# A change to a kernel

A Trainium2 kernel in Tile. Each change is traced through the code before it is run; then its result is given, and at the end why.

## The inputs

From the reference program:

~~~python
D_MODEL = 1024
BATCH = 1
SEQ = 256
DEPTH = 2
DEC_BATCH = 1
DEC_SEQ = 1024
PAST_LEN = 512
GRID_W = 64
D_MIX = 2 * D_MODEL
A_INNER = D_MIX // 2
A_HEAD_DIM = 64
A_HEADS = A_INNER // A_HEAD_DIM
A_GROUPS = 4
A_HPG = A_HEADS // A_GROUPS
A_D_STATE = 128
A_GN = A_GROUPS * A_D_STATE
A_CONV = 4
A_CONV_CH = A_INNER + 2 * A_GN
A_CHUNK = 128
A_IN = A_INNER + A_CONV_CH + 2 * A_HEADS
B_CH = D_MIX // 2
B_CONV = 31
B_IN = 3 * B_CH
L0_IN = A_IN + B_IN
L0_OUT = A_INNER + B_CH
C_WIDTH = D_MIX
C_GROUPS = 16
C_GROUP_DIM = C_WIDTH // C_GROUPS
C_CHUNK = 128
L1_IN = 3 * C_WIDTH
ALPHA = (2 * DEPTH) ** 0.25
BETA = (8 * DEPTH) ** -0.25
LN_EPS = 1e-5
RMS_EPS = 1e-5
POS_BASE = 10000.0
kernel_name = "hybrid_ssd_conformer_gmlp_diffusion_step"
_first_inputs = setup_inputs
_narrow_inputs = setup_inputs
~~~

The reference program's inputs, by name, type and shape:

~~~text
x_prompt: float32 [1, 256, 1024]
x_sample: float32 [1, 1024, 1024]
state_ssd_fwd_l0: float32 [1, 16, 64, 128]
state_ssd_bwd_l0: float32 [1, 16, 64, 128]
c: float32 [1, 1024]
c_ctx: float32 [1024]
ada_w_l0: float32 [1024, 3072]
ada_b_l0: float32 [3072]
w_in_l0: float32 [1024, 6176]
a_conv_w_l0: float32 [4, 2048]
a_conv_b_l0: float32 [2048]
a_dt_bias_f_l0: float32 [16]
a_dt_bias_b_l0: float32 [16]
a_log_f_l0: float32 [16]
a_log_b_l0: float32 [16]
a_d_l0: float32 [16]
a_norm_w_l0: float32 [1024]
b_conv_w_l0: float32 [31, 1024]
b_conv_b_l0: float32 [1024]
b_ln_g_l0: float32 [1024]
b_ln_b_l0: float32 [1024]
w_out_l0: float32 [2048, 1024]
ln_g_l0: float32 [1024]
ln_b_l0: float32 [1024]
ada_w_l1: float32 [1024, 3072]
ada_b_l1: float32 [3072]
w_in_l1: float32 [1024, 6144]
c_ln_g_l1: float32 [2048]
c_ln_b_l1: float32 [2048]
c_ws_l1: float32 [16, 128, 128]
c_bs_l1: float32 [16, 128]
w_out_l1: float32 [2048, 1024]
ln_g_l1: float32 [1024]
ln_b_l1: float32 [1024]
~~~

## The kernel

This version passes the check below. Parts that the changes do not touch are left out, as marked.

~~~python
from contextlib import ExitStack
import concourse.bass as bass
import concourse.tile as tile
from concourse import mybir
F32 = mybir.dt.float32
F32R = mybir.dt.float32r
AF = mybir.ActivationFunctionType
ALU = mybir.AluOpType
MULT, ADD, SUB, MAX, MIN, POW = ALU.mult, ALU.add, ALU.subtract, ALU.max, ALU.min, ALU.pow
ALPHA = 4.0 ** 0.25
EPS = 1e-5
NT = 10
POOL_TAPS = 12
COLS = {}
_o = 0
for _n, _w in [("ident", 128), ("trif", 128), ("trib", 128), ("cond", 16), ("sel", 2),
               ("cw4", 64), ("cb4", 16), ("normw", 8),
               ("cw31", 248), ("cb31", 8), ("blng", 8), ("blnb", 8), ("lng0", 8), ("lnb0", 8)]:
    COLS[_n] = (_o, _w)
    _o += _w
NCOLS = _o
NROWS = 80
class Steps:
    def __init__(self):
        self.q = []
        self.fill = []
        self.post = []
        self.after = []
        self.tot = self.w = self.p = 0.0
    def begin(self, steps, main_time):
        self.flush()
        self.q = list(steps)
        self.q.reverse()
        self.tot = sum(w for w, _ in steps)
        self.w = self.p = 0.0
        self.main = main_time
    def tick(self, dt, go=True):
        self.p += dt
        self.post = [(n - 1, f) for n, f in self.post]
        while self.post and self.post[0][0] <= 0:
            self.post.pop(0)[1]()
        if self.fill:
            self.fill.pop(0)()
        lim = self.tot * min(1.0, self.p / self.main) + 1e-9
        while go and self.q and self.w + self.q[-1][0] <= lim:
            w, fn = self.q.pop()
            self.w += w
            fn()
        q, self.after = self.after, []
# ... lines 50 to 54 left out
    def later(self, fn, n=1):
        self.post.append((n, fn))
    def settle(self):
        while self.after:
            self.after.pop(0)[1]()
        while self.post:
            self.post.pop(0)[1]()
    def drain(self):
        while self.fill:
            self.fill.pop(0)()
    def flush(self):
        while self.q:
            self.q.pop()[1]()
def build(tc, I, O):
    nc = tc.nc
    V, S, G, PE, SP = nc.vector, nc.scalar, nc.gpsimd, nc.tensor, nc.sync
    with ExitStack() as ctx:
        sb = ctx.enter_context(tc.tile_pool(name="sb", bufs=1))
        pp = ctx.enter_context(tc.tile_pool(name="pp", bufs=1, space=bass.MemoryType.PSUM))
        dr = ctx.enter_context(tc.tile_pool(name="dr", bufs=1, space=bass.MemoryType.DRAM))
        Rh = sb.tile([128, NT, 8, 128], F32R, name="Rh")
        Rl = sb.tile([128, NT, 8, 128], F32R, name="Rl")
        WS = 1056
        Wr = sb.tile([128, 6, WS], F32R, name="Wr")
        C4 = sb.tile([128, 8, 4], F32R, name="C4")
        NF = 16096
        F = sb.tile([128, NF], F32, name="F")
        XW = 10240
        PS = [pp.tile([128, 512], F32, name=f"ps{i}") for i in range(8)]
        def dram(name, shape):
            return O[name] if name in O else dr.tile(shape, F32, name=name)
# ... lines 86 to 97 left out
        fo = [0]
        def falloc(n, at=None):
            if at is not None:
                return F[:, at:at + n]
            a = F[:, fo[0]:fo[0] + n]
            fo[0] += n
            assert fo[0] <= NF, fo[0]
            return a
        cols = falloc(NCOLS)
        def col(name, a=0, b=None):
            o, w = COLS[name]
            return cols[:, o + a:o + (a + 1 if b is None else b)]
        ident = col("ident", 0, 128)
        trif = col("trif", 0, 128)
        trib = col("trib", 0, 128)
        ones = col("trif", 127).to_broadcast([128, 128])
        rows = falloc(NROWS)
        sc = falloc(16)
        mod0 = falloc(48)
        mod1 = falloc(48)
        A1 = falloc(16)
        B1 = falloc(16)
        arow = falloc(32)
        normh = falloc(8)
        mhalf = falloc(16)
        dts = [[falloc(80) for _ in range(5)] for _ in range(2)]
        raw = [falloc(WS) for _ in range(2)]
        FB = fo[0]
# ... lines 126 to 129 left out
        def mm_bank():
            mmi[0] += 1
            return PS[(mmi[0] - 1) % nmm[0]]
        def sd_bank():
            sdi[0] += 1
            return PS[nmm[0] + (sdi[0] - 1) % (8 - nmm[0] - nad[0])]
        def tch(ap):
            return ap.rearrange("p (t c) -> p t c", c=128)
        def bc(ap, n):
            return ap.rearrange("p (a o) -> p a o", o=1).to_broadcast([ap.shape[0], ap.shape[1], n])
        def bcm(ap, n):
            return ap.rearrange("p (o a) -> p o a", o=1).to_broadcast([ap.shape[0], n, ap.shape[1]])
        def mm(out, a, b, st, sp):
            PE.matmul(out=out, lhsT=a, rhs=b, start=st, stop=sp)
        small_i = [0]
        smalls = falloc(12 * 12)
        def small(n):
            i = small_i[0] % 12
            small_i[0] += 1
            return smalls[:, i * 12:i * 12 + n]
        FB = fo[0]
        def rstd_of(var, out, n=1):
            t = small(n)
            G.tensor_scalar(out=t, in0=var, scalar1=1.0, scalar2=EPS, op0=MULT, op1=ADD)
            G.tensor_tensor(out=out, in0=t, in1=mhalf[:, 0:n], op=POW)
        pieces = []
        rc = [0]
        def ring3(i):
            return Wr[:, i % 3, :], Wr[:, 3 + i % 3, :]
        class WStream:
            def __init__(self):
                self.loaded = 0
                self.split_n = 0
                self.eng = "v"
            def load(self):
                i = self.loaded
                if i >= len(pieces):
                    return
                src, n, _, r = pieces[i]
                SP.dma_start(out=r[:, 0:n], in_=src)
                self.loaded += 1
            def need(self, i):
                while self.split_n <= i and self.split_n < len(pieces):
                    j = self.split_n
                    while self.loaded <= j:
                        self.load()
                    src, n, slot, r = pieces[j]
                    h, l = slot()
                    r = r[:, 0:n]
                    h_, l_ = h, l
                    if len(h.shape) == 2:
                        h_, l_ = h[:, 0:n], l[:, 0:n]
                    else:
                        r = r.rearrange("p (t c) -> p t c", t=2)
                    S.activation(out=h_, in_=r, func=AF.Copy)
                    e = V if self.eng == "v" or (self.eng == "x" and j % 2) else G
                    e.tensor_tensor(out=l_, in0=r, in1=h_.bitcast(F32), op=SUB)
                    pieces[j] = (src, n, (h, l), None)
                    self.split_n += 1
                    while self.loaded < max(self.split_n + 2, min(self.split_n + 6, 18)) and self.loaded < len(pieces):
                        self.load()
            def get(self, i):
                self.need(i)
                return pieces[i][2]
        W = WStream()
        def add_piece(src, n, slot, r=None):
            pieces.append((src, n, slot, raw[len(pieces) % 2] if r is None else r))
            return len(pieces) - 1
        SUBS = [(0, 2), (2, 4), (6, 4)]
        def cm_sub(bank, wp, s, ks=range(8)):
            t0, nt = SUBS[s]
            out = tch(bank[:, 0:nt * 128])
            h, l = wp
            for k in ks:
                a, b = h[:, k * 128:(k + 1) * 128], l[:, k * 128:(k + 1) * 128]
                rh, rl = Rh[:, t0:t0 + nt, k, :], Rl[:, t0:t0 + nt, k, :]
                mm(out, a, rh, k == 0, False)
                mm(out, a, rl, False, False)
                mm(out, b, rh, False, k == 7)
        def tm_tile(out, wps, t, w):
            for k in range(8):
                h, l = wps[k // 4]
                q = k % 4
                a, b = h[:, q * w:(q + 1) * w], l[:, q * w:(q + 1) * w]
                rh, rl = Rh[:, t, k, :], Rl[:, t, k, :]
                mm(out, rh, a, k == 0, False)
                mm(out, rh, b, False, False)
                mm(out, rl, a, False, k == 7)
        sd = Steps()
        ada_at = {}
        T256, T512 = 2.6, 5.2
        def cm_block(pi, evac, look=1):
            W.need(pi + (2 if pi in ada_at else look))
            wp = W.get(pi)
            for s in range(3):
                b = mm_bank()
                cm_sub(b, wp, s)
                evac(s, b)
                sd.tick(T256 if s == 0 else T512)
        def split_r(t, src, eng):
            rh = Rh[:, t].rearrange("p k c -> p (k c)")
            rl = Rl[:, t].rearrange("p k c -> p (k c)")
            S.activation(out=rh, in_=src, func=AF.Copy)
            eng.tensor_tensor(out=rl, in0=src, in1=rh.bitcast(F32), op=SUB)
        def transposes(dst, srcs):
            for i, s in enumerate(srcs):
                PE.transpose(dst[:, i * 128:(i + 1) * 128], s, ident)
        with tc.manual_schedule():
            X0 = sb.tile([128, XW], F32, tag="X", name="X0")
            def xa(o, n):
                return X0[:, o:o + n]
            SP.dma_start(out=cols, in_=I["cols"])
            S.dma_start(out=rows, in_=I["rows"].partition_broadcast(128))
            posr = falloc(64)
            posc = falloc(256)
            V.memset(mhalf, -0.5)
            V.tensor_scalar(out=normh, in0=col("normw", 0, 8), scalar1=0.5, scalar2=None, op0=MULT)
            S.activation(out=arow, in_=rows[:, 32:64], func=AF.Exp)
            V.tensor_scalar(out=arow, in0=arow, scalar1=-1.0, scalar2=None, op0=MULT)
            S.activation(out=sc, in_=col("cond", 0, 16), func=AF.Silu)
            sc2 = sc.rearrange("p (k r) -> p k r", r=2)
            S.activation(out=C4[:, :, 0:2], in_=sc2, func=AF.Copy)
            V.tensor_tensor(out=C4[:, :, 2:4], in0=sc2, in1=C4[:, :, 0:2].bitcast(F32), op=SUB)
            S.dma_start(out=posr, in_=I["posr_c"])
            S.dma_start(out=posc, in_=I["posc_c"])
            def ada_piece(pi, q, bank):
                h, l = W.get(pi)
                for kk in range(2):
                    k = 2 * q + kk
                    part = (lambda a: a[:, kk * 512:(kk + 1) * 512]) if len(h.shape) == 2 else (lambda a: a[:, kk, :])
                    mm(bank[0:4, :], C4[:, k, :], part(h), k == 0, False)
                    mm(bank[0:4, :], C4[:, k, :], part(l), False, k == 7)
            def ada_cols(rowt, bank, mod, j):
                for c in range(4):
                    mm(bank[:, 2 * c:2 * c + 2], rowt[0:5, c * 128:(c + 1) * 128], col("sel", 0, 2)[0:5], True, True)
                S.activation(out=mod[:, 8 * j:8 * j + 8], in_=bank[:, 0:8], func=AF.Copy)
            def ada_gate(rowt, bank, layer, j):
                mm(bank[0:2, :], col("sel", 0, 2)[0:5], rowt[0:5, :], True, True)
                S.activation(out=rowt[0:2, :], in_=bank[0:2, :], func=AF.Copy)
                SP.dma_start(out=grD[layer, :, (j - 4) * 512:(j - 3) * 512], in_=rowt[0:2, :])
            aord = (0, 2, 1, 3)
            raw6 = raw + [xa(6144 + i * 1024, 1024) for i in range(4)]
            def add3(src, n=1024, r=None):
                i = rc[0]
                rc[0] += 1
                return add_piece(src, n, (lambda: ring3(i)), r)
            def add_r(src, i):
                v = lambda R: R[:, 2 * i:2 * i + 2, 4:8, :].rearrange("p t k c -> p t (k c)")
                return add_piece(src, 1024, (lambda: (v(Rh), v(Rl))), raw6[len(pieces) % 6])
            wB = [[None] * 3 for m in range(8)]
            wa0 = {}
            for j in aord[0:2]:
                wa0[j] = [add3(I["ada0"][j, q], 1024, raw6[len(pieces) % 6]) for q in range(4)]
            for i in range(2):
                wB[0][i] = add3(I["wB"][0, i], 1024, raw6[len(pieces) % 6])
            for n, j in enumerate(aord[2:4]):
                wa0[j] = [add_r(I["ada0"][j, q], (4 * n + q) % 5) for q in range(4)]
            adaq = [(0, j, q) for j in (4, 5) for q in range(4)] + [(1, j, q) for j in range(4) for q in range(4)]
            adaq.reverse()
            def add_cm(src, with_ada):
                i = add3(src)
                if with_ada:
                    add_ada(i)
                return i
            def add_ada(i):
                if adaq:
                    l, j, q = adaq.pop()
                    ada_at.setdefault(i, []).append((add3(I[f"ada{l}"][j, q]), l, j, q))
            for _ in range(3):
                add_ada(wB[0][1])
            for m in range(9):
                for mm_, j in ((m, 0), (m, 1), (m - 1, 2)):
                    if 0 <= mm_ < 8 and wB[mm_][j] is None:
                        wB[mm_][j] = add_cm(I["wB"][mm_, j], True)
            ar = [falloc(512) for _ in range(4)]
            for n, j in enumerate(aord):
                SP.dma_start(out=ar[n][4:5, :], in_=I["adab"][0:1, j * 512:(j + 1) * 512])
            for _ in range(6):
                W.load()
            W.eng = "v"
            xb = [falloc(1280) for _ in range(4)] + [xa(i * 1280, 1280) for i in range(4)]
            tf = [falloc(1280) for _ in range(3)]
            def load_x(k):
                S.dma_start(out=xb[k], in_=I["xT"][k])
                xl = xb[k][:, 256:1280].rearrange("p (r c) -> p r c", c=64)
                if k < 4:
                    pe_ = bc(posr[:, k * 16:(k + 1) * 16], 64)
                else:
                    pe_ = bcm(posc[:, (k - 4) * 64:(k - 3) * 64], 16)
                G.tensor_tensor(out=xl, in0=xl, in1=pe_, op=ADD)
            def ada_half(hf, banks, cbanks):
                for n in (2 * hf, 2 * hf + 1):
                    j = aord[n]
                    for q in range(4):
                        W.need(wa0[j][q] + 1)
                        if n == 0:
                            load_x(q)
                        if n == 1 and q >= 2:
                            load_x(2 * q)
                            load_x(2 * q + 1)
                        ada_piece(wa0[j][q], q, banks[n % 2])
                    S.activation(out=ar[n][0:4, :], in_=banks[n % 2][0:4, :], func=AF.Copy)
                for n in (2 * hf, 2 * hf + 1):
                    j = aord[n]
                    ada_cols(ar[n], cbanks[n % 2], mod0, j)
                    if j >= 2:
                        sl_ = mod0[:, 8 * j:8 * j + 8]
                        V.tensor_scalar(out=sl_, in0=sl_, scalar1=1.0, scalar2=None, op0=ADD)
                for k in range(4 * hf, 4 * hf + 4):
                    x, t = xb[k], tf[k % 3]
                    for r, (a, b) in enumerate(((0, 256), (256, 1280))):
                        V.tensor_scalar(out=t[:, a:b], in0=x[:, a:b], scalar1=mod0[:, 16 + 2 * k + r:17 + 2 * k + r],
                                        scalar2=mod0[:, 2 * k + r:2 * k + r + 1], op0=MULT, op1=ADD)
                    S.activation(out=Rh[:, :, k, :], in_=tch(t), func=AF.Copy)
                    e = G if k % 2 else V
                    e.tensor_tensor(out=Rl[:, :, k, :], in0=tch(t), in1=Rh[:, :, k, :].bitcast(F32), op=SUB)
            def first_blocks(ks):
                for k in ks:
                    for a in range(2):
                        for s in range(3):
                            cm_sub(PS[3 * a + s], W.get(wB[0][a]), s, (k,))
            ada_half(0, PS[0:2], PS[2:4])
            first_blocks(range(4))
            ada_half(1, PS[6:8], PS[6:8])
            first_blocks(range(4, 8))
            fo[0] = FB
            nad[0] = 1
            nmm[0] = 4
            wG = []
            for g in range(4):
                z = [add3(I["wz"][g, q], 1056) for q in range(2)]
                b4 = [add3(I["wA"][g, j]) for j in range(4)]
                wG.append((z, b4))
            wOB = [[add3(I["wout0"][1, nb, q]) for q in range(2)] for nb in range(4)]
            assert not adaq
            zsil = [falloc(256) for _ in range(2)]
            rowt = F[:, fo[0] - 512:fo[0]]
            fin_ada = []
            def ada_next(i):
                if fin_ada:
                    fin_ada.pop()()
                for a in ada_at.get(i, ()):
                    ada_next1(*a)
            def ada_next1(pi, l, j, q):
                if q == 0:
                    bank_ada[0] = PS[7]
                    SP.dma_start(out=rowt[4:5, :], in_=I["adab"][l:l + 1, j * 512:(j + 1) * 512])
                bank = bank_ada[0]
                ada_piece(pi, q, bank)
                if q < 3:
                    return
                S.activation(out=rowt[0:4, :], in_=bank[0:4, :], func=AF.Copy)
                fin_ada.append(lambda: ada_fin(l, j))
            bank_ada = [None]
            def ada_fin(l, j):
                bank = sd_bank()
                if j >= 4:
                    ada_gate(rowt, bank, l, j)
                    return
                ada_cols(rowt, bank, mod1, j)
                if j == 3:
                    m1 = mod1.rearrange("p (c r) -> p c r", r=2)
                    a1 = A1.rearrange("p (c r) -> p c r", r=2)
                    b1 = B1.rearrange("p (c r) -> p c r", r=2)
                    V.tensor_scalar(out=a1, in0=m1[:, 8:16, :], scalar1=1.0, scalar2=None, op0=ADD)
                    V.tensor_tensor(out=b1, in0=a1, in1=bc(col("lnb0", 0, 8), 2), op=MULT)
                    V.tensor_tensor(out=b1, in0=b1, in1=m1[:, 0:8, :], op=ADD)
                    V.tensor_tensor(out=a1, in0=a1, in1=bc(col("lng0", 0, 8), 2), op=MULT)
            cin = [falloc(1326) for _ in range(2)]
            cm = [falloc(1282) for _ in range(4)]
# ... lines 400 to 411 left out
            USEG = [(15, 256), (286, 512), (798, 512)]
            def conv31_steps(m):
                u, aD, aP = us[m % 3], accD[m % 2], accP[m % 2]
                wc = lambda k: col("cw31", m * 31 + k)
                n = 1295
                nd = 31 - POOL_TAPS
                st = []
                def d0():
                    V.tensor_scalar(out=aD[:, 0:n], in0=u[:, 0:n], scalar1=wc(0), scalar2=col("cb31", m), op0=MULT, op1=ADD)
                def dk(k):
                    V.scalar_tensor_tensor(out=aD[:, 0:n], in0=u[:, k:k + n], scalar=wc(k), in1=aD[:, 0:n], op0=MULT, op1=ADD)
                def pk(k, first):
                    o = aP if first else tmpP[k % 2]
                    S.activation(out=o[:, 0:n], in_=u[:, k:k + n], func=AF.Copy, scale=wc(k))
                    if not first:
                        G.tensor_tensor(out=aP[:, 0:n], in0=aP[:, 0:n], in1=o[:, 0:n], op=ADD)
                def fin():
                    V.tensor_tensor(out=aD[:, 0:n], in0=aD[:, 0:n], in1=aP[:, 0:n], op=ADD)
                    def store():
                        SP.dma_start(out=cD[m, :, 0:256], in_=aD[:, 0:256])
                        SP.dma_start(out=cD[m, :, 256:1280], in_=aD[:, 271:1295])
                    sd.later(store, 2)
                pi = 0
                for k in range(nd):
                    st.append((1.0, d0 if k == 0 else (lambda k=k: dk(k))))
                    while pi < POOL_TAPS and (pi + 1) * nd <= (k + 1) * POOL_TAPS:
                        st.append((0.0, (lambda k=nd + pi, f=(pi == 0): pk(k, f))))
                        pi += 1
                st.append((1.0, fin))
                return st
            def merge(a, b):
                if not b:
                    return a
                ta, tb = sum(w for w, _ in a) or 1, sum(w for w, _ in b) or 1
                out, ia, ib, ca, cb = [], 0, 0, 0.0, 0.0
                while ia < len(a) or ib < len(b):
                    if ib >= len(b) or (ia < len(a) and ca / ta <= cb / tb):
                        out.append(a[ia]); ca += a[ia][0]; ia += 1
                    else:
                        out.append(b[ib]); cb += b[ib][0]; ib += 1
                return out
            W.eng = "v"
            blocks = []
            for m in range(8):
                st = conv31_steps(m - 1) if m else []
                u = us[m % 3]
                def e_glu(s, b):
                    n = SUBS[s][1] * 128
                    S.activation(out=sig[s], in_=b[:, 0:n], func=AF.Sigmoid)
                def e_val(s, b, u=u):
                    o, n = USEG[s]
                    V.tensor_tensor(out=u[:, o:o + n], in0=b[:, 0:n], in1=sig[s], op=MULT)
                def e_gate(s, b, m=m):
                    n = SUBS[s][1] * 128
                    t = sgt[(m * 3 + s) % 3]
                    S.activation(out=t[:, 0:n], in_=b[:, 0:n], func=AF.Silu)
                    S.dma_start(out=sgD[m, :, SUBS[s][0] * 128:SUBS[s][0] * 128 + n], in_=t[:, 0:n])
                blocks.append((m, st, e_glu, e_val, e_gate))
            for m in range(9):
                if m < 8:
                    _, st, e_glu, e_val, _ = blocks[m]
                    sd.begin(st, 39.0)
                    if m == 0:
                        for a, e in enumerate((e_glu, e_val)):
                            for s in range(3):
                                e(s, PS[3 * a + s])
                        W.need(wB[0][1] + 9)
                        ada_next(wB[0][1])
                        continue
                    for j, e in enumerate((e_glu, e_val)):
                        cm_block(wB[m][j], e)
                        ada_next(wB[m][j])
                else:
                    sd.begin(conv31_steps(7), 39.0)
                if m > 0:
                    cm_block(wB[m - 1][2], blocks[m - 1][4])
                    ada_next(wB[m - 1][2])
            pend = []
            while fin_ada:
# ... lines 491 to 496 left out
            lmb = [xa(5120 + i * 1024, 1024) for i in range(2)]
            def ln_stats(banks):
                stt = small(12)
                mv = small(2)
                for h in range(2):
                    V.bn_stats(stt[:, h * 6:(h + 1) * 6], banks[h][:, :])
                V.bn_aggr(mv, stt)
                rs = small(1)
                rstd_of(mv[:, 1:2], rs)
                nm = small(1)
                V.scalar_tensor_tensor(out=nm, in0=mv[:, 0:1], scalar=-1.0, in1=rs, op0=MULT, op1=MULT)
                return rs, nm
            mb_post = []
            def lnb_steps():
                st = []
                tmp = {}
                def ldc(t):
                    SP.dma_start(out=lct[t % 2].rearrange("p (m c) -> p m c", c=128),
                                 in_=cD[:, :, t * 128:(t + 1) * 128].rearrange("m p c -> p m c"))
                def lds(t):
                    SP.dma_start(out=lsg[t % 2].rearrange("p (m c) -> p m c", c=128),
                                 in_=sgD[:, :, t * 128:(t + 1) * 128].rearrange("m p c -> p m c"))
                def a(t):
# ... lines 520 to 532 left out
                    for h in range(2):
                        S.activation(out=x[:, h * 512:(h + 1) * 512], in_=bk[h][:, :], func=AF.Copy)
                    rs, nm = ln_stats([x[:, 0:512], x[:, 512:1024]])
                    V.tensor_scalar(out=x, in0=x, scalar1=rs, scalar2=nm, op0=MULT, op1=ADD)
                def b(t):
                    if t >= NT - 2 and mb_post:
                        mb_post.pop(0)()
                    x = lxn[t % 3]
# ... lines 541 to 544 left out
                    for m in range(8):
                        S.activation(out=o[:, m * 128:(m + 1) * 128], in_=bk[m // 4][:, (m % 4) * 128:(m % 4 + 1) * 128],
                                     func=AF.Silu, scale=col("blng", m), bias=col("blnb", m))
                    G.tensor_tensor(out=o, in0=o, in1=lsg[t % 2], op=MULT)
                    def store():
                        SP.dma_start(out=mBD[t], in_=o)
                        if t + 2 < NT:
                            lds(t + 2)
                    mb_post.append(store)
                for t in range(NT + 2):
                    if t < NT:
                        st.append((1.0, (lambda t=t: a(t))))
                    if t >= 2:
                        st.append((1.0, (lambda t=t - 2: b(t))))
                st.append((0.0, lambda: [f() for f in mb_post] and mb_post.clear()))
                return st
            lnb = lnb_steps()
            cw4 = cols[:, COLS["cw4"][0]:COLS["cb4"][0] + 16]
            V.tensor_scalar(out=cw4, in0=cw4, scalar1=0.5, scalar2=None, op0=MULT)
            zst = [falloc(256) for _ in range(2)]
            Mt = [xa(9728, 512), falloc(512)]
            AB = [falloc(1024) for _ in range(2)]
            yt = [falloc(256) for _ in range(2)] + [col("cw31", 0, 256)]
            dtr = falloc(80)
            dtw = [zsil[1][:, 0:80], zsil[1][:, 80:160]]
# ... lines 570 to 576 left out
            def coff(c):
                return c * 128 if c < 2 else 258 + (c - 2) * 128
            def dt_chain(g):
# ... lines 580 to 582 left out
                q = wd
                def c0():
                    V.tensor_scalar(out=n, in0=x, scalar1=-1.0, scalar2=None, op0=MULT)
                    V.tensor_tensor(out=n, in0=n, in1=x, op=MIN)
                    S.activation(out=n, in_=n, func=AF.Exp)
                def c1():
                    V.tensor_scalar(out=r, in0=n, scalar1=2.0, scalar2=None, op0=ADD)
                    V.reciprocal(out=r, in_=r)
                    V.tensor_tensor(out=n, in0=n, in1=r, op=MULT)
                    V.tensor_tensor(out=r, in0=n, in1=n, op=MULT)
                    V.tensor_scalar(out=q, in0=r, scalar1=1.0 / 17, scalar2=None, op0=MULT)
                def c2(ds):
                    for d in ds:
                        V.scalar_tensor_tensor(out=q, in0=q, scalar=1.0 / d, in1=r, op0=ADD, op1=MULT)
                def c3():
                    V.scalar_tensor_tensor(out=q, in0=q, scalar=1.0, in1=n, op0=ADD, op1=MULT)
                    V.tensor_scalar(out=q, in0=q, scalar1=2.0, scalar2=None, op0=MULT)
                    V.scalar_tensor_tensor(out=dt, in0=x, scalar=0.0, in1=q, op0=MAX, op1=ADD)
                    for d in range(2):
                        V.tensor_tensor(out=n[:, d * 40:(d + 1) * 40].rearrange("p (c h) -> p c h", h=4),
                                        in0=dt[:, d * 40:(d + 1) * 40].rearrange("p (c h) -> p c h", h=4),
                                        in1=bcm(arow[:, d * 16 + 4 * g:d * 16 + 4 * g + 4], NT), op=MULT)
                return [c0, c1, lambda: c2((15, 13, 11, 9)), lambda: c2((7, 5, 3)), c3]
            def dt_chain2(g):
                dt, Ac, eA, wd, dec = dts[g % 2]
# ... lines 608 to 614 left out
                mm(b2[0:40, 128:256], dA[:, 40:80], trib, True, True)
                V.tensor_scalar(out=Ac, in0=bk[:, 0:80], scalar1=-1.0, scalar2=None, op0=MULT)
                ro = zsil[0]
                V.tensor_copy(ro[0:40, :], b2[0:40, 0:256])
                SP.dma_start(out=abD[g].rearrange("d p i -> p d i"), in_=ro[0:40, :].rearrange("p (d i) -> p d i", i=128))
                S.activation(out=eA, in_=bk[:, 0:80], func=AF.Exp)
                S.activation(out=dec, in_=bk[:, 80:160], func=AF.Exp)
                V.tensor_tensor(out=wd, in0=bk[:, 80:160], in1=Ac, op=ADD)
                S.activation(out=wd, in_=wd, func=AF.Exp)
                V.tensor_tensor(out=wd, in0=wd, in1=dt, op=MULT)
                V.tensor_tensor(out=Ac[:, 40:80], in0=Ac[:, 40:80], in1=Ac[:, 0:40], op=SUB)
            def ssd_steps(g, cms, tail):
# ... lines 627 to 629 left out
                def sl(d, c):
                    return slice(d * 40 + c * 4, d * 40 + c * 4 + 4)
                def h4(ap):
                    return ap.rearrange("p (h d) -> p h d", d=64)
                def tk(c):
                    return tok[:, c * 512:(c + 1) * 512]
                def prep(c):
                    o = coff(c)
                    bk = sd_bank()
                    transposes(bk, [x0[:, o:o + 128], x1[:, o:o + 128], Bm[:, o:o + 128]])
                    mm(bk[:, 384:512], Bm[:, o:o + 128], Cm[:, o:o + 128], True, True)
                    S.activation(out=tk(c), in_=bk[:, :], func=AF.Copy)
                def xw(c, d):
                    G.tensor_tensor(out=h4(X2[c % 3]), in0=h4(tk(c)[:, 0:256]), in1=bc(wd[:, sl(d, c)], 64), op=MULT)
                def hbv(c):
                    return Hb[:, c * 256:(c + 1) * 256]
                def upd(out, h, c, d, s_):
                    G.tensor_tensor(out=h4(out), in0=h4(h), in1=bc(dec[:, sl(d, c)], 64), op=MULT)
                    V.tensor_tensor(out=out, in0=out, in1=s_, op=ADD)
# ... lines 649 to 666 left out
                def ab_load(c):
                    a = AB[c % 2]
                    for d in range(2):
                        SP.dma_start(out=a[:, d * 512:(d + 1) * 512],
                                     in_=abD[g, d, c * 4:c * 4 + 4, :].rearrange("h i -> (h i)").partition_broadcast(128))
                def arg(c):
                    a = AB[c % 2]
                    for h in range(4):
                        q, q2 = slice(h * 128, (h + 1) * 128), slice(512 + h * 128, 640 + h * 128)
                        V.scalar_tensor_tensor(out=a[:, q], in0=a[:, q2], scalar=nA[:, sl(1, c)][:, h:h + 1], in1=a[:, q],
                                               op0=ADD, op1=MIN)
                def cbg(c):
                    a = AB[c % 2]
                    for h in range(4):
                        q, q2 = slice(h * 128, (h + 1) * 128), slice(512 + h * 128, 640 + h * 128)
                        S.activation(out=a[:, q2], in_=a[:, q], func=AF.Exp, bias=nA[:, sl(0, c)][:, h:h + 1])
                    for h in range(4):
                        q = slice(h * 128, (h + 1) * 128)
                        S.activation(out=cbd[:, q], in_=cbfb[:, 0:128], func=AF.Copy, scale=dt[:, sl(0, c)][:, h:h + 1])
                    for h in range(4):
                        q = slice(h * 128, (h + 1) * 128)
                        V.scalar_tensor_tensor(out=cbd[:, q], in0=cbfb[:, 128:256], scalar=dt[:, sl(1, c)][:, h:h + 1],
                                               in1=cbd[:, q], op0=MULT, op1=ADD)
                def msk(c):
                    cbt = tk(c)[:, 384:512]
                    G.tensor_tensor(out=cbfb[:, 0:128], in0=cbt, in1=trif, op=MULT)
                    G.tensor_tensor(out=cbfb[:, 128:256], in0=cbt, in1=trib, op=MULT)
                    if c != 9:
                        xw(c, 0)
                def sm(c):
                    V.tensor_tensor(out=Mt[c % 2], in0=AB[c % 2][:, 512:1024], in1=cbd, op=MULT)
                pb = {}
                def sb1(c):
                    a = Mt[c % 2]
                    o = coff(c)
                    b1, b2 = sd_bank(), sd_bank()
                    pb[c] = (b1, b2)
                    if c != 1:
                        mm(b2[:, 256:512], Cm[:, o:o + 128], hbv(c), True, True)
                    if c != 0:
                        mm(b2[:, 0:256], Cm[:, o:o + 128], Hf[c % 2], True, True)
                    for h in range(4):
                        mm(b1[:, h * 64:(h + 1) * 64], a[:, h * 128:(h + 1) * 128], tk(c)[:, h * 64:(h + 1) * 64], True, True)
                def sfw(c, b1):
                    s_ = b1[:, 256:512]
                    hf = Hf[c % 2]
                    mm(s_, tk(c)[:, 256:384], X2[c % 3], True, True)
                    if c == 0:
                        V.tensor_copy(Hf[1], s_)
                    elif c == 1:
                        upd(hbv(0), hf, c, 0, s_)
                        SP.dma_start(out=O["hf"][:, g * 256:(g + 1) * 256], in_=hbv(0))
                    else:
                        upd(Hf[(c + 1) % 2], hf, c, 0, s_)
                def xd(c):
                    G.tensor_tensor(out=h4(tk(c)[:, 256:512]), in0=h4(tk(c)[:, 0:256]),
                                    in1=bc(rows[:, 64 + 4 * g:68 + 4 * g], 64), op=MULT)
                def sb2y(c):
                    b1, b2 = pb.pop(c)
                    for d, has, o in ((0, c != 0, tk(c)[:, 0:256]), (1, c != 1, yt[c % 3])):
                        if has:
                            V.tensor_tensor(out=h4(o), in0=h4(b2[:, d * 256:(d + 1) * 256]), in1=bc(eA[:, sl(d, c)], 64), op=MULT)
                    o = tk(c)[:, 256:512]
                    V.tensor_tensor(out=o, in0=o, in1=b1[:, 0:256], op=ADD)
                rsd = {}
                def zmul(c):
                    y, t0, t1 = yt[c % 3], tk(c)[:, 0:256], tk(c)[:, 256:512]
                    if c >= 2:
                        G.tensor_tensor(out=y, in0=y, in1=t0, op=ADD)
                    G.tensor_tensor(out=y, in0=t0 if c == 1 else y, in1=t1, op=ADD)
                    G.tensor_tensor(out=y, in0=y, in1=zst[c % 2], op=MULT)
                def square(c):
                    ss = small(1)
                    S.activation(out=zst[c % 2], in_=yt[c % 3], func=AF.Square, accum_out=ss)
                    t1 = small(1)
                    rsd[c] = small(1)
                    G.tensor_scalar(out=t1, in0=ss, scalar1=1.0 / 1024, scalar2=EPS, op0=MULT, op1=ADD)
                    G.tensor_tensor(out=rsd[c], in0=t1, in1=mhalf[:, 0:1], op=POW)
                def scale(c):
                    S.activation(out=yt[c % 3], in_=yt[c % 3], func=AF.Identity, scale=rsd.pop(c))
                def scc(c):
                    y = yt[c % 3]
                    bk = sd_bank()
                    transposes(bk, [y[:, 0:128], y[:, 128:256]])
                    for i in range(2):
                        S.activation(out=y[:, i * 128:(i + 1) * 128], in_=bk[:, i * 128:(i + 1) * 128], func=AF.Identity,
                                     scale=normh[:, 2 * g + i:2 * g + i + 1])
                    S.dma_start(out=mAD[c, :, 2 * g * 128:(2 * g + 2) * 128], in_=y)
                def z_load(c):
                    SP.dma_start(out=zst[c % 2], in_=zD[c, :, g * 256:(g + 1) * 256])
                def front(c):
                    if c == 0:
                        ab_load(0)
                        ab_load(1)
                        z_load(0)
                st.append((LEAD, lambda: None))
                for c in range(NT):
                    st.append((0.8, (lambda c=c: prep(c))))
# ... lines 765 to 808 left out
                def __init__(self, src, rawt, lim=NT):
                    self.src, self.raw, self.done, self.ldn, self.lim = src, rawt, 0, 0, lim
                    self.ahead()
                def ahead(self):
                    while self.ldn < min(self.lim, self.done + 2):
                        t = self.ldn
                        SP.dma_start(out=self.raw[t if t < 2 else t % 2 - 2], in_=self.src[t])
                        self.ldn += 1
                def sp(self, t):
                    while self.done <= t:
                        d = self.done
                        split_r(d, self.raw[d if d < 2 else d % 2 - 2], V)
                        self.done += 1
                        self.ahead()
                def allow(self, lim):
                    self.lim = lim
                    self.ahead()
            LEAD = 5.0
# ... lines 827 to 829 left out
            for g in range(4):
# ... lines 831 to 833 left out
                pend = []
                W.need(zp[1])
                W.need(zp[1] + 1)
                wps = [W.get(zp[0]), W.get(zp[1])]
                for t in range(NT):
                    b = mm_bank()
# ... lines 840 to 844 left out
                    V.tensor_tensor(out=dtr.rearrange("p (d c h) -> p d c h", d=2, h=4)[:, :, t, :],
                                    in0=b[:, 256:264].rearrange("p (d h) -> p d h", h=4),
                                    in1=rows[:, 0:32].rearrange("p (d h) -> p d h", h=16)[:, :, 4 * g:4 * g + 4], op=ADD)
                    sd.tick(T256)
                sd.settle()
# ... lines 850 to 871 left out
                        def tp():
                            for k in range(1, 4):
                                V.scalar_tensor_tensor(out=ob[:, a:e], in0=ib[:, a + k:e + k], scalar=w4(k), in1=ob[:, a:e],
                                                       op0=MULT, op1=ADD)
                        def th():
                            S.activation(out=ib[:, a:e], in_=ob[:, a:e], func=AF.Tanh)
                        def ml():
                            V.scalar_tensor_tensor(out=ob[:, a:e], in0=ib[:, a:e], scalar=1.0, in1=ob[:, a:e], op0=ADD, op1=MULT)
# ... lines 880 to 920 left out
                def start():
                    SP.dma_start(out=yrt[0], in_=ysrc[0])
                    pre(0)
# ... lines 924 to 941 left out
            def ring16(X, i0, lead):
                w = [(Wr[:, (i0 + i) % 3, :], Wr[:, 3 + (i0 + i) % 3, :]) for i in range(3)]
                x = [(X[:, 2 * i * 1024:(2 * i + 1) * 1024], X[:, (2 * i + 1) * 1024:(2 * i + 2) * 1024]) for i in range(5)]
                p = w[0:lead] + x + w[lead:3]
                n = [0]
                def nxt():
                    n[0] += 1
                    return p[(n[0] - 1) % 8]
                return nxt
            def add16(src, r):
                pr_ = r()
                return add_piece(src, 1024, (lambda: pr_))
# ... lines 954 to 962 left out
            def pre0(t):
                x = xr[t % 2]
                if t < 2:
                    SP.dma_start(out=x, in_=I["x_prompt"][t * 128:(t + 1) * 128, :])
                    return
                SP.dma_start(out=x, in_=I["x_sample"][(t - 2) * 128:(t - 1) * 128, :])
                for i in range(2):
                    SP.dma_start(out=pr[i * 64:(i + 1) * 64], in_=I["posr_t"][2 * (t - 2) + i].partition_broadcast(64))
                G.tensor_tensor(out=x[:, 0:512], in0=x[:, 0:512], in1=pr, op=ADD)
                G.tensor_tensor(out=x[:, 512:1024], in0=x[:, 512:1024], in1=pc, op=ADD)
            def halves(bk):
                return [(h, slice(h * 512, (h + 1) * 512), bk[h]) for h in range(2)]
# ... lines 975 to 1003 left out
            def hook_ob(nb, t):
                if nb != 3:
                    return
                if t == 3:
                    sd.flush()
                    X1 = sb.tile([128, XW], F32R, tag="X", name="X1")
# ... lines 1010 to 1023 left out
            def hook_oa(nb, t):
                if t == 9 and nb == 1:
                    W.need(oa["v"][0][1])
# ... lines 1027 to 1067 left out
            X2t = sb.tile([128, XW], F32, tag="X", name="X2t")
            xo = [0]
            def xal(n):
                a = X2t[:, xo[0]:xo[0] + n]
                xo[0] += n
                assert xo[0] <= XW
                return a
# ... lines 1075 to 1089 left out
            def vload(g):
                SP.dma_start(out=vg[g % 3], in_=vD[g].rearrange("p t d -> p (t d)"))
                SP.dma_start(out=wst[g % 2], in_=I["cws"][g])
            def vnorm(g, t):
                x = vg[g % 3][:, t * 128:(t + 1) * 128]
                V.tensor_scalar(out=x, in0=x, scalar1=vrs[:, t:t + 1], scalar2=vnm[:, t:t + 1], op0=MULT, op1=ADD)
            def vaff(g):
                x = tch(vg[g % 3])
                G.tensor_tensor(out=x, in0=x, in1=bcm(lgr[:, g * 128:(g + 1) * 128], NT), op=MULT)
                G.tensor_tensor(out=x, in0=x, in1=bcm(lbr[:, g * 128:(g + 1) * 128], NT), op=ADD)
            def mixg(g, s):
                t0, nt = SUBS[s]
                bk = sd_bank()
                x = vg[g % 3]
                for i in range(nt):
                    mm(bk[:, i * 128:(i + 1) * 128], x[:, (t0 + i) * 128:(t0 + i + 1) * 128], wst[g % 2], True, True)
                V.tensor_tensor(out=tch(st_[g % 2][:, t0 * 128:(t0 + nt) * 128]), in0=tch(bk[:, 0:nt * 128]),
                                in1=bcm(bsr[:, g * 128:(g + 1) * 128], nt), op=ADD)
            def norm_steps(g):
                st = []
                for t in range(NT):
                    st.append((1.0, (lambda t=t: vnorm(g, t))))
                st.append((1.0, (lambda: vaff(g))))
                return st
# ... lines 1114 to 1126 left out
                def e_u(s, b):
                    t0, nt = SUBS[s]
                    if g == 0:
                        V.tensor_copy(st_[1][:, t0 * 128:(t0 + nt) * 128], b[:, 0:nt * 128])
                        if s == 2:
                            for q in range(3):
                                mixg(0, q)
                            V.tensor_tensor(out=s_, in0=s_, in1=st_[1], op=MULT)
                        return
                    sl_ = s_[:, t0 * 128:(t0 + nt) * 128]
                    V.tensor_tensor(out=sl_, in0=b[:, 0:nt * 128], in1=sl_, op=MULT)
# ... lines 1138 to 1144 left out
                    def store():
                        SP.dma_start(out=pD[g // 8, t0:t0 + nt, :, (g % 8) * 128:(g % 8 + 1) * 128].rearrange("t p c -> p t c"),
                                     in_=tch(p_[:, 0:n_]))
# ... lines 1148 to 1164 left out
            X3 = sb.tile([128, XW], F32R, tag="X", name="X3")
# ... lines 1166 to 1179 left out
            def pre1(t):
                x = xr[t % 2]
                SP.dma_start(out=x, in_=xhD[t])
                G.tensor_tensor(out=x, in0=x, in1=l0g, op=MULT)
                G.tensor_tensor(out=x, in0=x, in1=l0b, op=ADD)
# ... lines 1185 to 1219 left out
            def hook_o2(nb, t):
                if nb == 0 and t == 0:
                    W.need(iO + 15)
            out_first(mix["P"], wO1[0], y2D, yst1, 1.0, [], hook_o1)
            mix["O2"][1]()
def _layout(inp):
    import numpy as np
    f = lambda n: np.asarray(inp[n])
    A = {}
# ... lines 1229 to 1232 left out
    def pcol(v):
        return v.reshape(-1, 128).T
    def cmb(w, s):
        return w[:, s:s + 128].reshape(8, 128, 128).transpose(1, 0, 2).reshape(128, 1024)
    def tmp2(w, idx):
        b = w[:, idx].reshape(2, 4, 128, len(idx)).transpose(0, 2, 1, 3)
        return b.reshape(2, 128, 4 * len(idx))
# ... lines 1240 to 1262 left out
    cond = np.stack([f("c_ctx"), f("c")[0]], 0)
# ... lines 1264 to 1289 left out
_OUTS = {"yp": (256, 1024), "ys": (1024, 1024), "hf": (128, 1024), "hb": (128, 1024)}
def kernel(**inputs):
# ... lines 1292 to 1294 left out
    A = _layout(inputs)
    nc = bacc.Bacc("TRN2", target_bir_lowering=False, num_devices=1)
    I = {k: nc.dram_tensor("in_" + k, v.shape, mybir.dt.from_np(v.dtype), kind="ExternalInput").ap() for k, v in A.items()}
    O = {k: nc.dram_tensor("out_" + k, s, F32, kind="ExternalOutput").ap() for k, s in _OUTS.items()}
# ... lines 1299 to 1302 left out
    def state(a):
        return np.ascontiguousarray(a.T.reshape(1, 16, 64, 128))
# ... lines 1305 to 1307 left out
~~~

## The check

Each version is built for the chip and then run in the instruction-level simulator with its race detector on. The run must end, and the outputs must be finite and agree with the reference within bounds. A version can fail by a data race, a semaphore race, a deadlock, NaN or inf, wrong values, a read of memory that it has not written, or a refusal by the build. The simulator fills memory that was never written with NaN and refuses most reads of bytes that still belong to an earlier tile. Tile gives a tile its slot at its first write; tiles of one tag take their slots in the order in which the code first writes them, while other ready work may be reordered; a deadlock over slots is found when the kernel is built.

## Change 1, to the kernel above

~~~diff
--- before.py
+++ after.py
@@ -238,7 +238,8 @@
             X0 = sb.tile([128, XW], F32, tag="X", name="X0")
             def xa(o, n):
                 return X0[:, o:o + n]
-            SP.dma_start(out=cols, in_=I["cols"])
+            c0, c1 = COLS["cond"][0], COLS["sel"][0] + COLS["sel"][1]
+            SP.dma_start(out=cols[:, c0:c1], in_=I["cols"][:, c0:c1])
             S.dma_start(out=rows, in_=I["rows"].partition_broadcast(128))
             posr = falloc(64)
             posc = falloc(256)
@@ -302,11 +303,14 @@
                     if 0 <= mm_ < 8 and wB[mm_][j] is None:
                         wB[mm_][j] = add_cm(I["wB"][mm_, j], True)
             ar = [falloc(512) for _ in range(4)]
+            W.load()
+            S.dma_start(out=cols[:, 0:c0], in_=I["cols"][:, 0:c0])
+            S.dma_start(out=cols[:, c1:NCOLS], in_=I["cols"][:, c1:NCOLS])
+            for _ in range(5):
+                W.load()
+            W.eng = "v"
             for n, j in enumerate(aord):
                 SP.dma_start(out=ar[n][4:5, :], in_=I["adab"][0:1, j * 512:(j + 1) * 512])
-            for _ in range(6):
-                W.load()
-            W.eng = "v"
             xb = [falloc(1280) for _ in range(4)] + [xa(i * 1280, 1280) for i in range(4)]
             tf = [falloc(1280) for _ in range(3)]
             def load_x(k):
@@ -317,18 +321,19 @@
                 else:
                     pe_ = bcm(posc[:, (k - 4) * 64:(k - 3) * 64], 16)
                 G.tensor_tensor(out=xl, in0=xl, in1=pe_, op=ADD)
-            def ada_half(hf, banks, cbanks):
-                for n in (2 * hf, 2 * hf + 1):
-                    j = aord[n]
-                    for q in range(4):
-                        W.need(wa0[j][q] + 1)
-                        if n == 0:
-                            load_x(q)
-                        if n == 1 and q >= 2:
-                            load_x(2 * q)
-                            load_x(2 * q + 1)
-                        ada_piece(wa0[j][q], q, banks[n % 2])
-                    S.activation(out=ar[n][0:4, :], in_=banks[n % 2][0:4, :], func=AF.Copy)
+            def ada_run(n, qs, bank):
+                j = aord[n]
+                for q in qs:
+                    W.need(wa0[j][q] + 1)
+                    if n == 0:
+                        load_x(q)
+                    if n == 1 and q >= 2:
+                        load_x(2 * q)
+                        load_x(2 * q + 1)
+                    ada_piece(wa0[j][q], q, bank)
+                if qs[-1] == 3:
+                    S.activation(out=ar[n][0:4, :], in_=bank[0:4, :], func=AF.Copy)
+            def h_build(hf, cbanks):
                 for n in (2 * hf, 2 * hf + 1):
                     j = aord[n]
                     ada_cols(ar[n], cbanks[n % 2], mod0, j)
@@ -343,15 +348,22 @@
                     S.activation(out=Rh[:, :, k, :], in_=tch(t), func=AF.Copy)
                     e = G if k % 2 else V
                     e.tensor_tensor(out=Rl[:, :, k, :], in0=tch(t), in1=Rh[:, :, k, :].bitcast(F32), op=SUB)
-            def first_blocks(ks):
-                for k in ks:
-                    for a in range(2):
-                        for s in range(3):
-                            cm_sub(PS[3 * a + s], W.get(wB[0][a]), s, (k,))
-            ada_half(0, PS[0:2], PS[2:4])
-            first_blocks(range(4))
-            ada_half(1, PS[6:8], PS[6:8])
-            first_blocks(range(4, 8))
+            def first_blocks(k):
+                for a in range(2):
+                    for s in range(3):
+                        cm_sub(PS[3 * a + s], W.get(wB[0][a]), s, (k,))
+            ada_run(0, (0, 1, 2, 3), PS[0])
+            ada_run(1, (0, 1, 2, 3), PS[1])
+            W.eng = "g"
+            W.need(wB[0][1])
+            W.eng = "v"
+            h_build(0, PS[2:4])
+            for k in range(4):
+                first_blocks(k)
+                ada_run(2 + k // 2, (2 * (k % 2), 2 * (k % 2) + 1), PS[6 + k // 2])
+            h_build(1, PS[6:8])
+            for k in range(4, 8):
+                first_blocks(k)
             fo[0] = FB
             nad[0] = 1
             nmm[0] = 4
~~~

### Trace

1. The diff, hunk by hunk.
 - Hunk 1: the one load of `cols` becomes a load of `cols[:, c0:c1]` on the SP queue; `c0` and `c1` are new names.
 - Hunk 2: one `W.load()`, then two Activation-queue loads of `cols[:, 0:c0]` and `cols[:, c1:NCOLS]`, then five `W.load()`; the four `adab` row loads into `ar[n][4:5, :]` move behind them.
 - Hunk 3: `ada_half` is split into `ada_run(n, qs, bank)` and `h_build(hf, cbanks)`.
 - Hunk 4: `first_blocks` takes a single k; ada runs 2 and 3 are interleaved with k = 0..3 on banks PS[6] and PS[7]; `W.need(wB[0][1])` is pulled early with `W.eng = "g"`.

2. Numbers for hunk 1. The table gives ident 0..128, trif 128..256, trib 256..384, cond 384..400, sel 400..402, cw4 402..466, cb4 466..482, normw 482..490, cw31 490..738, then cb31, blng, blnb, lng0 and lnb0 up to NCOLS = 778. So c0 = 384 and c1 = 400 + 2 = 402. The first DMA covers columns 384..401 only. Source and destination slices both have 18 columns, so the shapes agree. The three loads together cover 0..384, 384..402 and 402..778 with no gap and no overlap.

3. Which reads of `cols` are traced between the first load and the two later ones? The unchanged lines after hunk 1 are these:
 - `V.memset(mhalf, -0.5)` reads nothing.
 - `V.tensor_scalar(out=normh, in0=col("normw", 0, 8), scalar1=0.5, ...)` reads columns 482..490.
 - `S.activation(out=sc, in_=col("cond", 0, 16), func=AF.Silu)` reads 384..400, which the first DMA wrote.
 - `arow` comes from `rows`, loaded in full by `S.dma_start(out=rows, ...)`.
 - The C4 lines read `sc`.

4. Who writes 482..490 before the `normh` line? `cols` is `falloc(NCOLS)`, the first slice of `F`, so these are bytes 1928..1960 of each row of F. Writers of F traced earlier are the 18-column DMA (384..401), `rows` (starts at 778) and `mhalf` (further along). None touches 482..490. Lines 86 to 97 and 126 to 129 are left out, but they stand before the `tc.manual_schedule()` block and before any shown load. The passing version loaded normw in its full `cols` DMA directly above. In the new version the only writer is `S.dma_start(out=cols[:, c1:NCOLS], ...)`, traced after `ar` is allocated and the first `W.load()`.

5. Could the dependency tracking place that DMA ahead of the read? The tracker orders by the order of the code: the read comes first and the write later, so the pair becomes write-after-read. The DMA on the Activation queue is made to wait for the Vector read. This block is also under `tc.manual_schedule()`. The Vector instruction therefore reads 8 columns on 128 partitions of SBUF that nothing has written, on every schedule. The simulator holds NaN there.

6. Is `normh` used? `scc` has `scale=normh[:, 2 * g + i:2 * g + i + 1]` on the way to `mAD`, and nothing printed recomputes `normh`. The value is live, so NaN would also travel through the first layer's output. The unwritten read comes first.

7. Other names moved in hunk 2. `sel` is read by `ada_cols`, inside 384..402, loaded. `ident` is first read by `transposes` in later phases, and `cw31`, `cb31` in `conv31_steps` for block 1; both follow the late loads in trace order. The halving of `cw4` also stands later. The `adab` rows go to `ar[n][4:5, :]`, read by `ada_cols` through `rowt[0:5, ...]` after `ada_run` has filled rows 0:4. Their loads are traced before both, so this closes. `ar[n]` is allocated before either load, and the falloc order is the same. `dt_chain` defines local functions called `c0` and `c1`, which shadow the outer integers only there.

8. Pieces. wa0[0] is 0..3, wa0[2] is 4..7, wB[0][0] is 8, wB[0][1] is 9, wa0[1] is 10..13, wa0[3] is 14..17. Ring slots for 0..9 are i % 3: piece 7 in 1, piece 8 in 2, piece 9 in 0. `ada_run(1, ...)` at q = 3 needs up to 8, then `W.need(9)` splits 9 into slot 0, whose earlier tenant 6 was consumed at q = 2. Under `"g"` the subtraction runs on GpSimd with SBUF operands only, which is legal.

9. Does a weight split into R clash with h? `add_r` uses k planes 4:8 of tiles 2i, 2i+1, with i = 0,1,2,3 for 10..13 and 4,0,1,2 for 14..17. `h_build(0)` writes k = 0..3 and `first_blocks(k)` for k < 4 reads those only. Piece 15 reuses i = 0: at k = 2, `ada_run(3, (0, 1))` needs 15 and 10 was consumed at k = 0. At k = 3, q = 3 needs 18, which takes ring slot 10 % 3 = 1 and leaves pieces 8 and 9 in slots 2 and 0. `h_build(1)` overwrites planes 4..7 after all eight were read. Closed.

10. Raw buffers. `raw6` lies at X0 columns 6144..10240 plus `raw`; `xb[4..7]` is X0 0..5120. They are disjoint, and the load limit inside `need` is unchanged.

11. Banks. Runs 0 and 1 use PS[0] and PS[1], copied out at q = 3. `h_build(0)` uses PS[2] and PS[3] and copies eight columns out before `first_blocks(0)` starts groups in PS[0..5]. Each of the six groups owns a bank, so its start flag at k = 0 clears no other group's bits; the Trainium skill's PSUM page says such a clear covers the whole 2 KiB bank on the quadrants written. Runs 2 and 3 accumulate over four pieces in PS[6] and PS[7], opened by k == 0 and read out before `ada_cols` reuses them. The interleave adds no clash.

12. Weighing. The restructured ada code, ring slots, R planes and banks all hold. The split load does not: `normh` is computed from columns 482..490 before their only writer is issued, and tracking preserves that wrong order. It is certain on every schedule and comes in the opening instructions. The forecast is a read of never-written memory; its symptom in the simulator may be reported as NaN, which is the nearest alternative letter.

Verdict before the run: it reads memory that it has not written, or goes out of bounds (chance of passing: 3 in 100).

### Result

The version read memory that it had not written, or went out of bounds.

~~~text
RuntimeError: Attempt to read data for sbuf tensor F_67 (id: 10) accessed memory that's uninitialized
~~~

## Trying a fix

Steps 3 to 5 found it: the uninitialised read in F_67 is the `normh` read of columns 482..490, traced before `S.dma_start(out=cols[:, c1:NCOLS], ...)`. The read must follow that load; moving it keeps the small first load, and no other printed read of `cols` precedes its load.

~~~diff
--- before.py
+++ after.py
@@ -245,5 +245,4 @@
             posc = falloc(256)
             V.memset(mhalf, -0.5)
-            V.tensor_scalar(out=normh, in0=col("normw", 0, 8), scalar1=0.5, scalar2=None, op0=MULT)
             S.activation(out=arow, in_=rows[:, 32:64], func=AF.Exp)
             V.tensor_scalar(out=arow, in0=arow, scalar1=-1.0, scalar2=None, op0=MULT)
@@ -307,4 +306,5 @@
             S.dma_start(out=cols[:, 0:c0], in_=I["cols"][:, 0:c0])
             S.dma_start(out=cols[:, c1:NCOLS], in_=I["cols"][:, c1:NCOLS])
+            V.tensor_scalar(out=normh, in0=col("normw", 0, 8), scalar1=0.5, scalar2=None, op0=MULT)
             for _ in range(5):
                 W.load()
~~~

The Vector read now follows the load of 402..778, so it becomes a tracked read-after-write, still far ahead of `scc`. Allocation order and space totals stay as they were. The load waits for no later Vector work, so the move closes no waiting cycle. What remains is a fault hidden behind the first one, in the interleaved ada runs or in a left-out line; the recount of ring slots, R planes and banks finds none. Chance of passing: 90 in 100.

The patched version passed the check.

The pass confirms that `normh` lacked an earlier writer, and it bears out the split loads and interleaved ada runs in the simulator (not run on a chip). The patch cures the fault and keeps the change. Vector work behind `normh`, such as the `W.eng = "v"` subtractions, now comes after the load of `cols[:, c1:NCOLS]`. By the printed code, a place behind the last `first_blocks(k)` would also serve.

## Why change 1 failed

The deciding rule is that Tile's tracking orders conflicting accesses by the order of the code, so a Vector read such as the `normh` one needs a writer earlier in the code; the order comes from the code and Tile's tracking, and the simulator's refusal of the read confirms it. In the original kernel the full `SP.dma_start(out=cols, in_=I["cols"])` above protected the `normh` line. A chip would be harmed (not run): `normh` would be computed from whatever SBUF held, and `scc` uses it as `scale` for the data stored to `mAD`.

The trace in hindsight. The forecast was right, and steps 3 to 5 decided it. Recounted, the ranges of `cols`, the ring slots of pieces 7, 8, 9 and 18 (1, 2, 0, 1) and the R planes of pieces 10 to 17 hold. Step 4 mentioned left-out lines and set them aside because they stand before the first shown load. The pass of the patched version, which leaves the interleaved ada runs and the early `W.need(wB[0][1])` unchanged, supports steps 8 to 11 in the simulator only.

To carry over. When one constant load is split and part of it is issued later, list every read of each column range between the old load and the new ones, including unchanged lines such as the one that computes `normh`.
